# A change to a kernel

A Trainium2 kernel in Tile for eight cores. Each change is traced through the code before it is run; then its result is given, and at the end why.

## The inputs

From the reference program:

~~~python
D_MODEL = 1024
BATCH = 1
SEQ = 256
DEPTH = 2
RET_HEADS = 4
RET_DK = 64
RET_DV = 128
FOX_HEADS = 4
FOX_DH = 64
MEM_HEADS = 4
MEM_DH = 64
MEM_LEN = 256
D_MIX = RET_HEADS * RET_DV + FOX_HEADS * FOX_DH + MEM_HEADS * MEM_DH
RET_CHUNK = 128
Q_BLOCK = 128
D_FF = 2752
N_EXPERTS = 8
TOP_K = 2
ROPE_BASE = 10000.0
EPS = 1e-6
N_DENSE = (DEPTH + 1) // 2
N_MOE = DEPTH // 2
IN_SPLIT = (RET_HEADS * RET_DK, RET_HEADS * RET_DK, RET_HEADS * RET_DV, RET_HEADS * RET_DV,
            FOX_HEADS * FOX_DH, FOX_HEADS * FOX_DH, FOX_HEADS * FOX_DH, FOX_HEADS,
            MEM_HEADS * MEM_DH)
IN_COLS = sum(IN_SPLIT)
kernel_name = "hybrid_retention_fox_memory_moe_trunk"
_drawn_inputs = setup_float32
def setup_float32(seed: int = 0) -> dict:
    key = jax.random.key(0)
    ks = jax.random.split(key, 22)
    f32 = jnp.float32
    def w(k, shape, fan_in):
        return jax.random.normal(k, shape, f32) * (fan_in ** -0.5)
    def gain(k, shape):
        return 1.0 + 0.02 * jax.random.normal(k, shape, f32)
    return {
        "x": jax.random.normal(ks[0], (BATCH, SEQ, D_MODEL), f32),
        "mem": jax.random.normal(ks[1], (BATCH, MEM_LEN, D_MODEL), f32),
        "attn_norm_g": gain(ks[2], (DEPTH, D_MODEL)),
        "w_in": w(ks[3], (DEPTH, D_MODEL, IN_COLS), D_MODEL),
        "forget_bias": jax.random.uniform(ks[4], (DEPTH, FOX_HEADS), f32, minval=1.0, maxval=3.0),
        "fox_q_norm_g": gain(ks[5], (DEPTH, FOX_DH)),
        "fox_k_norm_g": gain(ks[6], (DEPTH, FOX_DH)),
        "mem_q_norm_g": gain(ks[7], (DEPTH, MEM_DH)),
        "mem_k_norm_g": gain(ks[8], (DEPTH, MEM_DH)),
        "mem_norm_g": gain(ks[9], (DEPTH, D_MODEL)),
        "w_mem_kv": w(ks[10], (DEPTH, D_MODEL, 2 * MEM_HEADS * MEM_DH), D_MODEL),
        "out_norm_g": gain(ks[11], (DEPTH, D_MIX)),
        "w_out": w(ks[12], (DEPTH, D_MIX, D_MODEL), D_MIX),
        "ffn_norm_g": gain(ks[13], (DEPTH, D_MODEL)),
        "dense_w_gate": w(ks[14], (N_DENSE, D_MODEL, D_FF), D_MODEL),
        "dense_w_up": w(ks[15], (N_DENSE, D_MODEL, D_FF), D_MODEL),
        "dense_w_down": w(ks[16], (N_DENSE, D_FF, D_MODEL), D_FF),
        "router_w": w(ks[17], (N_MOE, D_MODEL, N_EXPERTS), D_MODEL),
        "expert_w_gate": w(ks[18], (N_MOE, N_EXPERTS, D_MODEL, D_FF), D_MODEL),
        "expert_w_up": w(ks[19], (N_MOE, N_EXPERTS, D_MODEL, D_FF), D_MODEL),
        "expert_w_down": w(ks[20], (N_MOE, N_EXPERTS, D_FF, D_MODEL), D_FF),
    }
def setup_float32(seed=0):
    import zlib
    import numpy as np
    out = dict(_drawn_inputs(seed))
    spreads = {}
    factors = {'fox_k_norm_g': 4.857, 'mem_k_norm_g': 2.827}
    for name, (base, spread) in spreads.items():
        noise = np.random.default_rng([zlib.crc32(name.encode()), seed]).standard_normal(out[name].shape)
        drawn = base * np.exp(spread * noise) if base else spread * noise
        out[name] = __import__('jax').numpy.asarray(drawn.astype(out[name].dtype))
    for name, factor in factors.items():
        out[name] = (out[name] * factor).astype(out[name].dtype)
    return out
def setup_inputs():
    return {k: jnp.asarray(v).astype(jnp.bfloat16) for k, v in setup_float32(0).items()}
~~~

## The kernel

This version passes the check below. Parts that the changes do not touch are left out, as marked.

~~~python
import math
import ml_dtypes
import numpy as np
import concourse.bass as bass
from concourse import mybir
ALL = ("core_a", "core_b", "hbm")
F32 = mybir.dt.float32
F32R = mybir.dt.float32r
BF = mybir.dt.bfloat16
F16 = mybir.dt.float16
U32 = mybir.dt.uint32
I32 = mybir.dt.int32
AF = mybir.ActivationFunctionType
ALU = mybir.AluOpType
AX = mybir.AxisListType
ENG = mybir.EngineType
EPS = 1e-6
P = 128
DFF = 2752
FS = DFF // 8
def input_shard_spec():
    return {
        "w_out": (None, None, ALL),
        "dense_w_gate": (None, None, ALL),
        "dense_w_up": (None, None, ALL),
        "dense_w_down": (None, ALL, None),
        "expert_w_gate": (None, ALL, None, None),
        "expert_w_up": (None, ALL, None, None),
        "expert_w_down": (None, ALL, None, None),
    }
# ... lines 31 to 34 left out
    half = 32
# ... lines 36 to 44 left out
        for blk in range(2):
# ... lines 46 to 51 left out
def kernel(tc, ins, outs):
    nc = tc.nc
    pe, act, dve, pool, sp_ = nc.tensor, nc.scalar, nc.vector, nc.gpsimd, nc.sync
    bt_d, rp_d = [nc.inline_tensor(t, name=f"tab{i}") for i, t in enumerate(_tables())]
    with tc.sbuf_pool(name="w", bufs=1) as wp, tc.sbuf_pool(name="s", bufs=1) as sp, \
            tc.sbuf_pool(name="t", bufs=2) as tp, \
# ... lines 58 to 64 left out
        def U(shape, dt=BF, off=None):
            uid[0] += 1
            n = int(np.prod(shape[1:])) * (4 if dt in (F32, F32R) else 2)
            o = uoff[0] if off is None else off
            if off is None:
                uoff[0] += (n + 31) // 32 * 32
            return up.tile(shape, dt, name=f"u{uid[0]}", offset=o)
        def enter(name, off=0):
            scope[0] = name
            cnt[0] = 0
            aoff[0] = off
        def W(shape, dt=BF):
            uid[0] += 1
            return wp.tile(shape, dt, name=f"w{uid[0]}")
        def S(shape, dt=F32, off=None):
            cnt[0] += 1
            if scope[0] == "g":
                return sp.tile(shape, dt, name=f"{scope[0]}{cnt[0]}")
            n = int(np.prod(shape[1:])) * (2 if dt in (BF, F16) else 4)
            o = aoff[0] if off is None else off
            if off is None:
                aoff[0] += (n + 31) // 32 * 32
            return ap.tile(shape, dt, name=f"{scope[0]}{cnt[0]}", offset=o)
        def T(shape, dt=F32, tag="t", bufs=2):
            return tp.tile(shape, dt, name=tag, bufs=bufs)
        def PS(shape=None, dt=F32):
            return pp.tile(shape or [P, 512], dt, name="ps")
        def mm(out, lhsT, rhs, start=True, stop=True):
            pe.matmul(out, lhsT=lhsT, rhs=rhs, start=start, stop=stop)
        def warm(n):
            f = PS()
            for _ in range(n):
                mm(f[:], ident, zer[:])
        def rsqrt(out, in_, scale, bias):
            act.activation(out, in_, AF.Ln, scale=scale, bias=bias)
            act.activation(out, out, AF.Exp, scale=-0.5)
        def after(later, earlier):
            tc.add_manual_dep(later.ins, earlier.ins.name, mybir.DependencyInfo(mybir.DependencyClass.Sync, mybir.DependencyReason.DATA),
                              reason="bounds the prefetches in flight")
        x = ins["x"]
        uoff[0] = 10272 + 8192
        xrow = U([P, 2, 1024])
        act.dma_start(out=xrow[:], in_=x[0].rearrange("(b p) d -> p b d", p=P))
        iota, pcol = W([P, 256], F16), W([P, 1], F32)
        pool.iota(iota[:], [[-1, 256]], base=-1, channel_multiplier=0, allow_small_or_imprecise_dtypes=True)
        pool.iota(pcol[:], [[0, 1]], base=-1, channel_multiplier=-1, allow_small_or_imprecise_dtypes=True)
        zer = W([P, 512])
        dve.memset(zer[:], 0.0)
        vecA = W([8, P])
        act.dma_start(out=vecA[:], in_=ins["attn_norm_g"][0].rearrange("(k p) -> k p", p=P))
        vec = W([28, P])
        V_MEM, V_A, V_B, V_M = 0, 16, 18, 20
        pool.dma_start(out=vec[V_A:V_A + 2, 0:64], in_=ins["mem_q_norm_g"][:, :])
        pool.dma_start(out=vec[V_A:V_A + 2, 64:128], in_=ins["fox_q_norm_g"][:, :])
        pool.dma_start(out=vec[V_B:V_B + 2, 0:64], in_=ins["mem_k_norm_g"][:, :])
        pool.dma_start(out=vec[V_B:V_B + 2, 64:128], in_=ins["fox_k_norm_g"][:, :])
        pool.dma_start(out=vec[V_MEM:V_MEM + 16, :], in_=ins["mem_norm_g"].rearrange("l (k p) -> (l k) p", p=P))
        pool.dma_start(out=vec[V_M:V_M + 8, :], in_=ins["ffn_norm_g"][1].rearrange("(k p) -> k p", p=P))
        rope_t = W([64, 512], F16)
        act.dma_start(out=rope_t[:], in_=rp_d[:, :])
        pid = nc.partition_id()
        hd = pid // 2
        b128 = (pid % 2) * P
        fbr = W([1, 2])
        bt = W([P, 260])
        pool.dma_start(out=bt[:], in_=bt_d[bass.ds(pid, 1)].rearrange("o p n -> p (o n)"))
        pool.dma_start(out=fbr[:], in_=ins["forget_bias"][:, bass.ds(hd, 1)].rearrange("l o -> o l"))
        act.preload_act_table_set("natural_log_exp_and_others")
        ybr, ybx = S([P, 8, P], F16), S([P, 8, P], F16)
        xbuf = S([P, 8, 256], F16)
        pbuf = [S([8, 256], F32R) for _ in range(2)]
        lbuf = S([P, 8, 18], F32)
        rsbuf = S([P, 8, 256], F16)
        fin = xbuf[:].bitcast(BF).rearrange("p r f -> p (r f)").rearrange("p (h r c) -> p h r c", h=2, r=8)
        shared = [t[:] for t in [ybr, ybx, xbuf, lbuf, rsbuf] + pbuf]
        with tc.collective(replica_groups=[list(range(8))], shared_outs=shared, sems=15) as cc:
            sems = iter(cc.sems)
            def gather(dst, src, pat):
                s = next(sems)
                inc = cc.remote_dma_broadcast_einops(dst, src, remote_sem=s, repeat=pat)
                cc.wait_inc(s, inc, acquire=[dst])
            def a2a(dst, src):
                s = next(sems)
                inc = cc.remote_dma_broadcast_einops(dst, src, remote_sem=s, rearrange="R p S f -> S p R f")
                cc.wait_inc(s, inc, acquire=[dst])
            memrow = U([P, 2, 1024])
            vecL = W([7, P])
            V_FFN, V_ATT1, V_OR, V_OX = 0, 2, 3, 5
            pool.dma_start(out=vecL[V_OX:V_OX + 2, 0:64], in_=ins["out_norm_g"][:, bass.ds(hd * 64 + 512, 64)])
            pool.dma_start(out=vecL[V_OX:V_OX + 2, 64:128], in_=ins["out_norm_g"][:, bass.ds(hd * 64 + 768, 64)])
            pool.dma_start(out=vecL[V_OR:V_OR + 2, :], in_=ins["out_norm_g"][:, bass.ds(hd * P, P)])
            pool.dma_start(out=vecL[V_FFN:V_FFN + 2, :], in_=ins["ffn_norm_g"][:, bass.ds(pid * P, P)])
            pool.dma_start(out=vecL[V_ATT1:V_ATT1 + 1, :], in_=ins["attn_norm_g"][1:2, bass.ds(pid * P, P)])
            decay, cf = bt[:, 0:256].bitcast(F16), bt[:, 256:260].bitcast(F32)
            rw = W([P, 8])
            queue = []
            tick = W([1, 8])
            def ld(dst, src):
                queue.append((dst, src))
            def feed(n, gated=True):
                g = pool.memset(tick[:], 0.0) if gated else None
                for i, (dst, src) in enumerate(queue[:n]):
                    d = sp_.dma_start(out=dst, in_=src)
                    if gated and i == 0:
                        after(d, g)
                del queue[:n]
            def load_win(l, part):
                src = ins["w_in"][l]
                def lw(dst, off, n):
                    return ld(dst, src[:, bass.ds(off, n)].rearrange("(k p) c -> p k c", p=P))
                if part == 0:
                    a = U([P, 8, 320], off=0)
                    lw(a[:, :, 0:64], hd * 64 + 256, 64)
                    lw(a[:, :, 64:128], hd * 64 + 1792, 64)
                    lw(a[:, :, 128:192], hd * 64, 64)
                    lw(a[:, :, 192:256], hd * 64 + 1536, 64)
                    lw(a[:, :, 256:320], hd * 64 + 2308, 64)
                    return a
                if part == 1:
                    v = U([P, 8, 193], off=5120)
                    lw(v[:, :, 192:193], hd + 2304, 1)
                    lw(v[:, :, 0:128], hd * 128 + 512, 128)
                    lw(v[:, :, 128:192], hd * 64 + 2048, 64)
                    return v
                g = U([P, 8, 128], off=8224)
                lw(g[:], hd * 128 + 1024, 128)
                return g
            def load_wmem(l):
                m = W([P, 8, 128])
                src = ins["w_mem_kv"][l]
                for o in range(2):
                    ld(m[:, :, o * 64:o * 64 + 64], src[:, bass.ds(hd * 64 + o * 256, 64)].rearrange("(k p) c -> p k c", p=P))
                return m
            def load_wo(l):
                o = W([P, 8, P])
                ld(o[:, 0:4, :], ins["w_out"][l, 0:512].rearrange("(k p) d -> p k d", p=P))
                for i in range(2):
                    ld(o[i * 64:i * 64 + 64, 4:8, :], ins["w_out"][l, 512 + i * 256:768 + i * 256].rearrange("(k p) d -> p k d", p=64))
                return o
            wqk0 = load_win(0, 0)
            wm0 = load_wmem(0)
# ... lines 206 to 210 left out
            for dst, nm in ((dg, "dense_w_gate"), (du, "dense_w_up")):
                for h in range(2):
                    ld(dst[:, 4 * h:4 * h + 4, :], ins[nm][0, 512 * h:512 * h + 512].rearrange("(k p) f -> p k f", p=P))
            feed(2, False)
            sp_.dma_start(out=memrow[:], in_=ins["mem"][0].rearrange("(b p) d -> p b d", p=P))
            feed(9, False)
            sp_.dma_start(out=rw[:], in_=ins["router_w"][0][bass.ds(pid * P, P)])
            for k in range(3):
                n = min(P, FS - k * P)
                ld(dd[0:n, k, :], ins["dense_w_down"][0, k * P:k * P + n])
            wm1 = load_wmem(1)
            feed(99, False)
# ... lines 223 to 245 left out
            def squares(dst, row):
                for b in range(2):
                    junk = T([P, 1024], BF, tag="junk", bufs=1)
                    act.activation(junk[:], row[:, b, :], AF.Square, accum_out=dst[:, b:b + 1])
# ... lines 250 to 276 left out
            def mem_transposes():
                for k2 in range(2):
                    memp = PS([P, 4, 2, P], BF)
                    for k in range(4):
                        for b in range(2):
                            pe.transpose(memp[:, k, b, :], memrow[:, b, (k2 * 4 + k) * P:(k2 * 4 + k + 1) * P], ident)
                    if k2:
                        act.activation(memT[:, 4:8, :], memp[:].rearrange("p k b t -> p k (b t)"), AF.Copy)
                    else:
                        dve.tensor_copy(memT[:, 0:4, :], memp[:].rearrange("p k b t -> p k (b t)"))
            def squares_mem():
                junk = T([P, 1024], BF, tag="junk", bufs=1)
                act.activation(junk[:], memrow[:, 0, :], AF.Square, accum_out=mssq[:, 0:1])
                junk2 = U([P, 1024], off=10272 + 6144)
                dve.scalar_tensor_tensor(junk2[:], memrow[:, 1, :], 1.0, memrow[:, 1, :], ALU.mult, ALU.mult, accum_out=mssq[:, 1:2])
# ... lines 292 to 294 left out
            def small():
                pr, pv2 = PS(), PS([P, 64], BF)
                for b in range(2):
                    mm(pr[0:1, b * P:(b + 1) * P], ssq[:, b:b + 1], identf[:])
                act.activation(part0[:], pr[0:1, 0:256], AF.Copy)
                pe.transpose(pv2[:, 0:28], vec[:], ident[0:28, 0:28])
                dve.tensor_copy(vc[:], pv2[:, 0:28])
                dve.scalar_tensor_tensor(gg[:], vc[:, V_A:V_A + 2], 0.125, vc[:, V_B:V_B + 2], ALU.mult, ALU.mult)
            mpart = [S([1, 256], F32R)]
            wmg = [U([P, 8, 128], F16, off=10272 + 4096 + 2048 * l) for l in range(2)]
            def mem_gain(l, first):
                g = vc[:, V_MEM + 8 * l:V_MEM + 8 * l + 8].rearrange("p (k o) -> p k o", o=1).to_broadcast([P, 8, 64])
                for h in range(2):
                    (pool if h else first).tensor_tensor(wmg[l][:, :, h * 64:h * 64 + 64], (wm0, wm1)[l][:, :, h * 64:h * 64 + 64], g, ALU.mult)
            def mem_keys(l):
                wm = wmg[l]
                pk = PS()
                for k in range(8):
                    mm(pk[0:64, 0:256], wm[:, k, 0:64], memT[:, k, :], k == 0, k == 7)
                mm(pk[0:P, 256:512], c64[0:1, :], mpart[0][:], True, False)
                sq = T([64, 256], BF, tag="msq", bufs=1)
                act.activation(sq[:], pk[0:64, 0:256], AF.Square)
                return pk, sq
            def mem_values(l, pk, sq):
                wm = wmg[l]
                pvv = PS([P, 2, 64])
                for b in range(2):
                    for k in range(8):
                        mm(pvv[:, b, :], memT[:, k, b * P:(b + 1) * P], wm[:, k, 64:128], k == 0, k == 7)
                mm(pk[:, 256:512], onesb[0:64, :], sq[:], False, True)
                return pk, pvv
            def mem_finish(pk, pvv):
                f = T([64, 256], F32, tag="mf", bufs=1)
                rsqrt(f[:], pk[0:64, 256:512], 1.0 / 64, epsc[0:64, 1:2])
                mk, mv = W([64, 256], F16), W([P, 2, 64], F16)
                dve.tensor_tensor(mk[:], pk[0:64, 0:256], f[:], ALU.mult)
                for b in range(2):
                    dve.tensor_scalar(mv[:, b, :], pvv[:, b, :], rmem[:, b:b + 1], None, ALU.mult)
                return mk, mv
            def attention(l, xg, part, K, wqk, wv, wg, mem=None):
# ... lines 335 to 337 left out
                R = S([P, 132])
# ... lines 339 to 354 left out
                def forget():
                    for b in range(2):
                        for k in range(8):
                            mm(pz[:, b:b + 1], xg[:, k, b * P:(b + 1) * P], wv[:, k, 192:193], k == 0, k == 7)
# ... lines 359 to 371 left out
                else:
# ... lines 373 to 380 left out
                    mm(pfb[:, 0:2], onesf[0:1, :], fbf[:])
                def rope(ps, n, first):
                    t1, t2 = S([64, n]), S([64, n])
                    c, s = [rope_t[:, o:o + 256] if n == 256 else rope_t[:, bass.ds(b128 + o, n)] for o in (0, 256)]
                    dve.tensor_tensor(t1[:], ps[0:64, 0:n], c, ALU.mult)
                    dve.tensor_tensor(t2[0:32, :], ps[32:64, 0:n], s[32:64, :], ALU.mult)
                    dve.tensor_tensor(t2[32:64, :], ps[0:32, 0:n], s[0:32, :], ALU.mult)
                    out = S([64, n], F16)
                    pool.tensor_tensor(out[:], t1[:], t2[:], ALU.add)
                    return out
# ... lines 391 to 405 left out
                def values():
                    for b in range(2):
                        for k in range(8):
                            mm(pvv2[:, b, 0:192], xg[:, k, b * P:(b + 1) * P], wv[:, k, 0:192], k == 0, k == 7)
# ... lines 410 to 426 left out
                def decayed():
                    for b in range(2):
                        dve.scalar_tensor_tensor(pret[:, b * P:(b + 1) * P], pR[:, b * P:(b + 1) * P], rcol[b], decay[:, b * P:(b + 1) * P], ALU.mult, ALU.mult)
# ... lines 430 to 439 left out
                def scaled():
                    for b in range(2):
                        act.activation(vs[:, b, :], pvv2[:, b, 0:192], AF.Copy, scale=rcol[b])
# ... lines 443 to 447 left out
                def fox():
                    for i in range(2):
                        mm(pS[:, 0:256], lfh[:, i, 0:1].to_broadcast([P, P]), tri[:], False, False)
                        mm(pS[:, 128:256], lfh[:, i, 1:2].to_broadcast([P, P]), tri[:, 0:128], False, False)
                    mm(pS[:, 0:256], fqT[64:128, :], fkT[64:128, :], False, True)
# ... lines 453 to 456 left out
                def top(i, ps):
                    dve.tensor_reduce(nm[:, i:i + 1], ps[:, 0:256], AX.X, ALU.max, negate=True)
                    act.activation(prb[:, i, :], ps[:, 0:256], AF.Exp, bias=nm[:, i:i + 1])
                def weighted(i):
                    pT = PS([P, 2, P], F16)
                    for b in range(2):
                        pe.transpose(pT[:, b, :], prb[:, i, b * P:(b + 1) * P], identh[:])
                    dve.tensor_copy(prT[:, 2 * i:2 * i + 2, :], pT[:])
                    o = slice(64 * i, 64 * i + 64)
                    for b in range(2):
                        mm(px[o, 0:128], mv[:, b, :] if i else vs[:, b, 128:192], prT[:, 2 * i + b, :], b == 0, b == 1)
                    for b in range(2):
                        mm(pc[o, 0:128], onesb[:, 0:64], prT[:, 2 * i + b, :], b == 0, b == 1)
                order = (0, 1) if l == 0 else (1, 0)
                pg = PS()
                def gate():
                    for k in range(8):
                        mm(pg[:, 0:128], wg[:, k, :], xg[:, k, qs], k == 0, k == 7)
# ... lines 475 to 522 left out
            def out_proj(wo, xres, zero=(), hot=0):
# ... lines 524 to 534 left out
                return pss
            def push_x(i, pss, gcol):
                enter("px", 24576)
                xg, sq = S([P, 256], F16), S([P, 256], BF)
# ... lines 539 to 549 left out
                for b in range(2):
                    act.activation(xn[:, b * P:(b + 1) * P], pss[b][:, 0:128], AF.Copy)
                return xn
            attention(0, xg0, part0, 1, wqk0, wv0, wg0)
            wqk1 = load_win(1, 0)
            wv1 = load_win(1, 1)
            wg1 = load_win(1, 2)
            cols = [(512 * c, 512 if c < 4 else 704) for c in range(5)]
            eg, eu = [[W([P, 8, 512 if c < 4 else 768]) for c in range(5)] for _ in range(2)]
            for c, (o, w) in enumerate(cols):
                for k in range(0, 8, 2):
                    for dst, nm in ((eg, "expert_w_gate"), (eu, "expert_w_up")):
                        ld(dst[c][:, k:k + 2, 0:w], ins[nm][0, 0, k * P:(k + 2) * P, o:o + w].rearrange("(k p) f -> p k f", p=P))
            feed(3)
            xres = push_x(0, out_proj(wo0, xres, hot=4), vl[:, V_FFN:V_FFN + 1])
            feed(13)
            mem_gain(1, pool)
            warm(5)
            for dst in (eg, eu):
                pool.memset(dst[4][:, :, 704:768], 0.0)
            enter("ffn")
            aT = [S([P, 256], F16) for _ in range(3)]
            m8 = S([P, 8, 256], F16)
            R = S([P, 256])
            for t in range(3):
                n = min(P, FS - t * P)
                pg, pu = PS(), PS()
                for ps, w in ((pg, dg), (pu, du)):
                    for k in range(8):
                        mm(ps[0:n, 0:256], w[:, k, t * P:t * P + n], xbuf[:, k, :], k == 0, k == 7)
                    if t == 0 and ps is pg:
                        pr = PS()
                        mm(pr[:, 0:256], c1[:], pbuf[0][:])
# ... lines 583 to 587 left out
                dve.tensor_tensor(u1[0:n], pu[0:n, 0:256], R[0:n], ALU.mult)
                dve.tensor_tensor(aT[t][0:n, :], g1[0:n], u1[0:n], ALU.mult)
            act.preload_act_table_set("natural_log_exp_and_others")
            groups = [(0, 1), (2, 3), (4, 5), (6,), (7,)]
            pds = {}
            def dense_down(g, ts):
                if g not in pds:
                    pds[g] = PS([P, len(groups[g]), 256])
                for t in ts:
                    n = min(P, FS - t * P)
                    for j, m in enumerate(groups[g]):
                        mm(pds[g][:, j, :], dd[0:n, t, m * P:(m + 1) * P], aT[t][0:n, :], t == 0 and j == 0, t == 2 and m == groups[g][-1])
                if ts[-1] == 2:
                    m, e = groups[g][0], groups[g][-1] + 1
                    if g % 2:
                        dve.tensor_copy(m8[:, m:e, :], pds[g][:])
                    else:
                        act.activation(m8[:, m:e, :], pds[g][:], AF.Copy)
            dense_down(0, (0, 1))
            dense_down(1, (0, 1))
            dense_down(0, (2,))
            dense_down(1, (2,))
            for g in (2, 3, 4):
                dense_down(g, (0, 1, 2))
            a2a(rsbuf[:], m8[:])
            feed(4)
            pss = [PS(), PS()]
            for b in range(2):
                mm(pss[b][:, 0:128], identf[:], xres[:, b * P:(b + 1) * P], True, False)
            mk1 = mem_finish(*mem_values(1, *mem_keys(1)))
            warm(1)
            for b in range(2):
                for r in range(8):
                    mm(pss[b][:, 0:128], ident, rsbuf[:, r, b * P:(b + 1) * P], False, r == 7)
            xres = push_x(1, pss, vl[:, V_ATT1:V_ATT1 + 1])
            feed(17)
            warm(4)
            attention(1, xbuf, pbuf[1], 8, wqk1, wv1, wg1, mk1)
            ed = [[None] * 22 for _ in range(2)]
            for h in range(2):
                for i in range(22):
                    t = (i + 6) % 22
                    e = U([P, 512], off=t * 2048 + h * 1024)
                    n = min(P, DFF - t * P)
                    if t == 21:
                        pool.memset(e[64:128, :], 0.0)
                    ld(e[0:n, :], ins["expert_w_down"][0, 0, t * P:t * P + n, h * 512:h * 512 + 512])
                    ed[h][t] = e[:]
            feed(4)
            enter("l1")
            rwg = W([P, 8], F32)
            dve.tensor_scalar(rwg[:], rw[:], vl[:, V_FFN + 1:V_FFN + 2], None, ALU.mult)
            pidc = W([P, 1], F32)
            dve.tensor_copy(pidc[:], cf[:, 0:1])
            gu = [PS([P, 2, 256]) for _ in range(4)]
            prs = [PS([P, P]) for _ in range(2)]
            for b in range(2):
                mm(prs[b][:], xres[:, b * P:(b + 1) * P], identf[:], True, False)
            pts = out_proj(wo1, xres, gu)
            xT, sqT = S([P, 256]), S([P, 256], BF)
            for b in range(2):
                bs = slice(b * P, (b + 1) * P)
                dve.tensor_copy(xT[:, bs], pts[b][:, 0:128])
                act.activation(sqT[:, bs], xT[:, bs], AF.Square)
            def rows1(b):
                for i, yb in enumerate((ybr, ybx)):
                    for h in range(4):
                        mm(prs[b][:], yb[:, 2 * h + b, :], wo1[:, 4 * i + h, :], False, i == 1 and h == 3)
            lp = S([P, 2, 9])
            xr = S([P, 2, P], F16)
            rows1(0)
            pl = PS([P, 2, 9])
            for b in range(2):
                mm(pl[:, b, 0:8], xT[:, b * P:(b + 1) * P], rwg[:])
            for b in range(2):
                mm(pl[:, b, 8:9], sqT[:, b * P:(b + 1) * P], onesb[:, 0:1])
            act.activation(xr[:, 0, :], prs[0][:], AF.Copy)
            dve.tensor_copy(lp[:], pl[:])
            gather(lbuf[:], lp[:].rearrange("p b f -> p (b f)"), "R p f -> S p R f")
            rows1(1)
            act.activation(xr[:, 1, :], prs[1][:], AF.Copy)
            gather(xbuf[:], xr[:].rearrange("p b d -> p (b d)"), "R p f -> S p R f")
            feed(len(queue))
            warm(3)
            enter("mo")
            yT = [S([P, 2, 256], F16) for _ in range(4)]
            for y in yT:
                pool.memset(y[:], 0.0)
            xall = xbuf[:].rearrange("p r (b d) -> p r b d", b=2)
            ls = S([P, 2, 9])
            dve.tensor_reduce(ls[:].rearrange("p b f -> p (b f)"), lbuf[:].rearrange("p r f -> p f r"), AX.X, ALU.add)
            rr = S([P, 2])
            rsqrt(rr[:], ls[:, :, 8], 1.0 / 1024, epsc[:, 0:1])
            act.preload_act_table_set("silu_and_others")
            mx = S([P, 2, 8])
            ix = S([P, 2, 8], U32)
            for b in range(2):
                dve.max_with_indices(mx[:, b, :], ix[:, b, :], ls[:, b, 0:8])
            eq = S([P, 2, 2])
            dve.tensor_scalar(eq[:], ix[:, :, 0:2], pidc[:], None, ALU.is_equal)
            sel = S([P, 2], F16)
            dve.tensor_tensor(sel[:], eq[:, :, 0], eq[:, :, 1], ALU.add)
            rs = S([P, 2])
            dve.tensor_tensor(rs[:], sel[:], rr[:], ALU.mult)
            pc = PS([P, 4])
            mm(pc[:, 2:3], tri[:, P:256], sel[:, 0:1], True, False)
            mm(pc[:, 2:3], tri[:, P:256], sel[:, 1:2], False, True)
            mm(pc[:, 0:1], tri[:, 0:P], sel[:, 0:1])
            mm(pc[:, 1:2], tri[:, P:256], sel[:, 0:1], True, False)
            mm(pc[:, 1:2], tri[:, 0:P], sel[:, 1:2], False, True)
            warm(2)
            ne = S([P, 1], mybir.dt.int32)
            dve.tensor_scalar(ne[:], pc[:, 2:3], -1.0, 1.0, ALU.mult, ALU.max)
            regs = {}
            def load_n(eng):
                n = eng.value_load(ne[0:1, 0:1], min_val=1, max_val=256)
                regs[eng] = [eng.shape_register(i) for i in range(3)]
                eng.move_shape(regs[eng][0:1], [[(1, n)]])
                return n
            def load_more(eng):
                n = eng.value_load(ne2[0:1, 0:1], min_val=1, max_val=128)
                if eng is pe:
                    eng.move_shape(regs[eng][1:2], [[(1, n)]])
                else:
                    eng.move_shape(regs[eng][1:2], [[(1, n), (P, 2)]])
                    eng.move_shape(regs[eng][2:3], [[(1, nv[eng]), (256, 2)]])
            nv = {e: load_n(e) for e in (pe, act)}
            def dyn(eng, a, i=0):
                return a.shape_from_register(regs[eng][i])
            pos = S([P, 3])
            dve.tensor_copy(pos[:], pc[:, 0:3])
            Pr = S([P, 2, 256], BF)
            for b in range(2):
                dve.tensor_scalar(Pr[:, b, :], iota[:], pos[:, b:b + 1], rs[:, b:b + 1], ALU.is_equal, ALU.mult)
            nv[dve] = load_n(dve)
            def copy(eng, out, in_, scale=None):
                if eng is act:
                    act.activation(out, in_, AF.Copy, scale=1.0 if scale is None else scale)
                elif scale is None:
                    dve.tensor_copy(out, in_)
                else:
                    dve.tensor_scalar(out, in_, scale, None, ALU.mult)
            hgo = aoff[0]
            hg = [S([P, 256], BF) for _ in range(8)]
            for k in range(8):
                ph = PS()
                for b in range(2):
                    mm(dyn(pe, ph[:, 0:256]), xall[:, k, b, :], dyn(pe, Pr[:, b, :]), b == 0, b == 1)
                eng = dve if k % 2 else act
                copy(eng, dyn(eng, hg[k][:]), dyn(eng, ph[:, 0:256]), gM[:, k:k + 1])
            ne1, ne2 = S([P, 1]), S([P, 1], mybir.dt.int32)
            dve.tensor_scalar(ne1[:], pos[:, 2:3], -128.5, 127.0, ALU.is_lt, ALU.mult)
            dve.tensor_scalar(ne2[:], ne1[:], 1.0, None, ALU.add)
            aT = [S([P, 2, 256], BF) for _ in range(11)]
            PwT = S([P, 2, 256], F16)
            xout = W([P, 2, P], F16)
            xf = xbuf[:].rearrange("p r f -> p (r f)")
            for t2 in range(11):
                pg, pu = gu[t2 % 2], gu[2 + t2 % 2]
                for j in range(2):
                    t = t2 * 2 + j
                    c = min(t // 4, 4)
                    for ps, w in ((pg, eg[c]), (pu, eu[c])):
                        for k in range(8):
                            mm(dyn(pe, ps[:, j, :]), w[:, k, (t - 4 * c) * P:(t - 4 * c + 1) * P], dyn(pe, hg[k][:]), k == 0, k == 7)
                s1 = T([P, 2, 256], F16, tag="s2")
                act.activation(s1[:], pg[:], AF.Silu)
                dve.tensor_tensor(aT[t2][:], s1[:], pu[:], ALU.mult)
                if t2 == 1:
                    dl = S([P, 2])
                    dve.tensor_tensor(dl[:], mx[:, :, 1], mx[:, :, 0], ALU.subtract)
                    dve.tensor_tensor(dl[:], dl[:], rr[:], ALU.mult)
                    wt = S([P, 2, 2])
                    act.activation(dl[:], dl[:], AF.Tanh, scale=0.5)
                if t2 == 2:
                    dve.tensor_scalar(wt[:, :, 0], dl[:], -0.5, 0.5, ALU.mult, ALU.add)
                    dve.tensor_scalar(wt[:, :, 1], dl[:], 0.5, 0.5, ALU.mult, ALU.add)
                    dve.tensor_tensor(wt[:], wt[:], eq[:], ALU.mult)
                    wc = S([P, 2])
                    dve.tensor_tensor(wc[:], wt[:, :, 0], wt[:, :, 1], ALU.add)
                    Pw = S([P, 2, 256], F16)
                    for b in range(2):
                        dve.tensor_scalar(Pw[:, b, :], iota[:], pos[:, b:b + 1], wc[:, b:b + 1], ALU.is_equal, ALU.mult)
                    for h in range(2):
                        dve.tensor_copy(xout[:, h, :], xf[:, bass.ds(h * 1024 + (pid % 4) * 256 + (pid // 4) * P, P)])
                if t2 == 6:
                    for eng in (pe, act, dve):
                        load_more(eng)
                if t2 == 4:
                    pw = PS([P, 2, 256], F16)
                    for sb in range(2):
                        for b in range(2):
                            pe.transpose(pw[:, sb, b * P:(b + 1) * P], Pw[:, b, sb * P:(sb + 1) * P], identh[:])
                    act.activation(PwT[:], pw[:], AF.Copy)
            m8 = [S([P, 2, 4, P], F16, off=hgo + 2048 * h) for h in range(2)]
            half = [rsbuf[:, 4 * h:4 * h + 4, :].rearrange("p a (b d) -> p (a b) d", b=2) for h in range(2)]
            pd = {}
            def down(h, ts):
                for i, t in ts:
                    for q in range(2):
                        if i == 0:
                            pd[2 * h + q] = PS([P, 2, 256])
                        for j in range(2):
                            m = 2 * q + j
                            mm(dyn(pe, pd[2 * h + q][:, j, :]), ed[h][t][:, m * P:(m + 1) * P], dyn(pe, aT[t // 2][:, t % 2, :]),
                               i == 0 and j == 0, i == 21 and j == 1)
            def rows(u, e0):
                copy(e0, dyn(e0, yT[u][:], 2), dyn(e0, pd[u][:], 2))
                pT, pU = PS([P, 2, P], F16), PS([P, 2, P])
                for i in range(2):
                    pe.transpose(pT[:, i, :], yT[u][:, i, 0:P], identh[:])
                for i in range(2):
                    mm(dyn(pe, pU[:, i, :], 1), yT[u][:, i, P:256], dyn(pe, ident, 1), i == 0, i == 1)
                y0, y1 = S([P, 2, P], BF), S([P, 2, P], BF)
                copy(e0, y0[:], pT[:])
                copy(e0, dyn(e0, y1[:], 1), dyn(e0, pU[:], 1))
                return y0, y1
            def scatter(u, ys, e0):
                y0, y1 = ys
                po = PS([P, 2, 2, P])
                for b in range(2):
                    mm(po[:, b].rearrange("p n d -> p (n d)"), PwT[:, 0, b * P:(b + 1) * P], y0[:].rearrange("p n d -> p (n d)"), True, False)
                    for i in range(2):
                        mm(dyn(pe, po[:, b, i, :], 1), PwT[:, 1, b * P:(b + 1) * P], dyn(pe, y1[:, i, :], 1), False, i == 1)
                copy(e0, m8[u // 2][:, :, 2 * (u % 2):2 * (u % 2) + 2, :], po[:])
            first = list(enumerate([(i + 6) % 20 for i in range(20)] + [20, 21]))
            second = list(enumerate((i + 6) % 22 for i in range(22)))
            down(0, first)
            down(1, second[:4])
            ys = [rows(0, act), rows(1, dve)]
            down(1, second[4:12])
            scatter(0, ys[0], act)
            scatter(1, ys[1], dve)
            a2a(half[0], m8[0][:].rearrange("p b q d -> p (b q) d"))
            down(1, second[12:])
            ys = [rows(2, act), rows(3, dve)]
            scatter(2, ys[0], act)
            scatter(3, ys[1], dve)
            pss = [PS([P, P]) for _ in range(2)]
            for h in range(2):
                mm(pss[h][:], identh[:], xout[:, h, :], True, False)
            fo = [S([P, P], BF) for _ in range(2)]
            s1, f0, f1 = [next(sems) for _ in range(3)]
            i1 = cc.remote_dma_broadcast_einops(half[1], m8[1][:].rearrange("p b q d -> p (b q) d"), remote_sem=s1, rearrange="R p S f -> S p R f")
            for r in range(8):
                mm(pss[0][:], identh[:], half[0][:, r, :], False, r == 7)
            dve.tensor_copy(fo[0][:], pss[0][:])
            j0 = cc.remote_dma_broadcast_einops(fin[:, 0], fo[0][:], remote_sem=f0, repeat="R p f -> S p R f")
            cc.wait_inc(s1, i1, acquire=[half[1]])
            rest_ = S([P, P], F16)
            dve.tensor_tensor(rest_[:], half[1][:, 6, :], half[1][:, 7, :], ALU.add)
            for r in range(6):
                mm(pss[1][:], identh[:], half[1][:, r, :], False, r == 5)
            dve.tensor_tensor(fo[1][:], pss[1][:], rest_[:], ALU.add)
            j1 = cc.remote_dma_broadcast_einops(fin[:, 1], fo[1][:], remote_sem=f1, repeat="R p f -> S p R f")
            cc.wait_inc(f0, j0, acquire=[fin[:, 0]])
            cc.wait_inc(f1, j1, acquire=[fin[:, 1]])
            for h in range(2):
                eng = act if h else nc.sync
                eng.dma_start(out=outs[0][0, :, h * 512:(h + 1) * 512].rearrange("(b p) d -> p b d", p=P),
                              in_=fin[:, h].rearrange("p (b q) c -> p b (q c)", b=2))
~~~

## The check

Each version is built for the chip and then run in the instruction-level simulator with its race detector on. The run must end, and the outputs must be finite and agree with the reference within bounds. A version can fail by a data race, a semaphore race, a deadlock, NaN or inf, wrong values, a read of memory that it has not written, or a refusal by the build. The simulator fills memory that was never written with NaN and refuses most reads of bytes that still belong to an earlier tile. Tile gives a tile its slot at its first write; tiles of one tag take their slots in the order in which the code first writes them, while other ready work may be reordered; a deadlock over slots is found when the kernel is built.

## Change 1, to the kernel above

~~~diff
--- before.py
+++ after.py
@@ -135,7 +135,11 @@
         pbuf = [S([8, 256], F32R) for _ in range(2)]
         lbuf = S([P, 8, 18], F32)
         rsbuf = S([P, 8, 256], F16)
-        fin = xbuf[:].bitcast(BF).rearrange("p r f -> p (r f)").rearrange("p (h r c) -> p h r c", h=2, r=8)
+        dcol, qc = (768, 256), (192, 64)
+        def parts(t):
+            f = t.rearrange("p r f -> p (r f)")
+            return f[:, 0:1536].rearrange("p (r c) -> p r c", r=8), f[:, 1536:2048].rearrange("p (r c) -> p r c", r=8)
+        fin = parts(xbuf[:].bitcast(BF))
         shared = [t[:] for t in [ybr, ybx, xbuf, lbuf, rsbuf] + pbuf]
         with tc.collective(replica_groups=[list(range(8))], shared_outs=shared, sems=15) as cc:
             sems = iter(cc.sems)
@@ -624,16 +628,28 @@
             warm(4)
             attention(1, xbuf, pbuf[1], 8, wqk1, wv1, wg1, mk1)
             ed = [[None] * 22 for _ in range(2)]
-            for h in range(2):
-                for i in range(22):
-                    t = (i + 6) % 22
-                    e = U([P, 512], off=t * 2048 + h * 1024)
-                    n = min(P, DFF - t * P)
-                    if t == 21:
-                        pool.memset(e[64:128, :], 0.0)
-                    ld(e[0:n, :], ins["expert_w_down"][0, 0, t * P:t * P + n, h * 512:h * 512 + 512])
-                    ed[h][t] = e[:]
-            feed(4)
+            src = ins["expert_w_down"][0, 0]
+            for i in range(22):
+                t = (i + 7) % 22
+                e = U([P, 768], off=t * 1536)
+                n = min(P, DFF - t * P)
+                if t == 21:
+                    pool.memset(e[64:128, :], 0.0)
+                ld(e[0:n, :], src[t * P:t * P + n, 0:768])
+                ed[0][t] = e[:]
+            for i in range(11):
+                t = (2 * i + 6) % 22
+                e = U([P, 2, 256], off=33792 + t * 512)
+                if t == 20:
+                    pool.memset(e[64:128, 1, :], 0.0)
+                    for k in range(2):
+                        n = min(P, DFF - (t + k) * P)
+                        ld(e[0:n, k, :], src[(t + k) * P:(t + k) * P + n, 768:1024])
+                else:
+                    ld(e[:], src[t * P:(t + 2) * P, 768:1024].rearrange("(k p) d -> p k d", p=P))
+                for k in range(2):
+                    ed[1][t + k] = e[:, k, :]
+            feed(3)
             enter("l1")
             rwg = W([P, 8], F32)
             dve.tensor_scalar(rwg[:], rw[:], vl[:, V_FFN + 1:V_FFN + 2], None, ALU.mult)
@@ -668,7 +684,7 @@
             act.activation(xr[:, 1, :], prs[1][:], AF.Copy)
             gather(xbuf[:], xr[:].rearrange("p b d -> p (b d)"), "R p f -> S p R f")
             feed(len(queue))
-            warm(3)
+            warm(10)
             enter("mo")
             yT = [S([P, 2, 256], F16) for _ in range(4)]
             for y in yT:
@@ -695,7 +711,7 @@
             mm(pc[:, 0:1], tri[:, 0:P], sel[:, 0:1])
             mm(pc[:, 1:2], tri[:, P:256], sel[:, 0:1], True, False)
             mm(pc[:, 1:2], tri[:, 0:P], sel[:, 1:2], False, True)
-            warm(2)
+            warm(4)
             ne = S([P, 1], mybir.dt.int32)
             dve.tensor_scalar(ne[:], pc[:, 2:3], -1.0, 1.0, ALU.mult, ALU.max)
             regs = {}
@@ -705,10 +721,12 @@
                 eng.move_shape(regs[eng][0:1], [[(1, n)]])
                 return n
             def load_more(eng):
-                n = eng.value_load(ne2[0:1, 0:1], min_val=1, max_val=128)
                 if eng is pe:
-                    eng.move_shape(regs[eng][1:2], [[(1, n)]])
+                    v = eng.value_load(new[0:1, 0:1], min_val=2, max_val=1025)
+                    eng.move_shape(regs[eng][1:2], [[(1, (v % 2) * 127 + 1)]])
+                    eng.move_shape(regs[eng][2:3], [[(1, v // 2)]])
                 else:
+                    n = eng.value_load(ne2[0:1, 0:1], min_val=1, max_val=128)
                     eng.move_shape(regs[eng][1:2], [[(1, n), (P, 2)]])
                     eng.move_shape(regs[eng][2:3], [[(1, nv[eng]), (256, 2)]])
             nv = {e: load_n(e) for e in (pe, act)}
@@ -738,9 +756,15 @@
             ne1, ne2 = S([P, 1]), S([P, 1], mybir.dt.int32)
             dve.tensor_scalar(ne1[:], pos[:, 2:3], -128.5, 127.0, ALU.is_lt, ALU.mult)
             dve.tensor_scalar(ne2[:], ne1[:], 1.0, None, ALU.add)
+            nw, new = S([P, 1]), S([P, 1], mybir.dt.int32)
+            dve.tensor_scalar(nw[:], pos[:, 2:3], 6.0, 600.0, ALU.mult, ALU.add)
+            dve.tensor_scalar(nw[:], nw[:], 512.0, 1.0, ALU.min, ALU.max)
+            nf = S([P, 1])
+            dve.tensor_scalar(nf[:], pos[:, 2:3], -128.5, None, ALU.is_lt)
+            dve.scalar_tensor_tensor(new[:], nw[:], 2.0, nf[:], ALU.mult, ALU.add)
             aT = [S([P, 2, 256], BF) for _ in range(11)]
             PwT = S([P, 2, 256], F16)
-            xout = W([P, 2, P], F16)
+            xout = W([P, 256], F16)
             xf = xbuf[:].rearrange("p r f -> p (r f)")
             for t2 in range(11):
                 pg, pu = gu[t2 % 2], gu[2 + t2 % 2]
@@ -768,8 +792,11 @@
                     Pw = S([P, 2, 256], F16)
                     for b in range(2):
                         dve.tensor_scalar(Pw[:, b, :], iota[:], pos[:, b:b + 1], wc[:, b:b + 1], ALU.is_equal, ALU.mult)
-                    for h in range(2):
-                        dve.tensor_copy(xout[:, h, :], xf[:, bass.ds(h * 1024 + (pid % 4) * 256 + (pid // 4) * P, P)])
+                    for e in (3, 0, 1, 2):
+                        blk = (pid % 4) * 3 + e if e < 3 else (pid % 4) + 12
+                        pool.tensor_copy(xout[:, e * 64:e * 64 + 64], xf[:, bass.ds((blk // 2) * 256 + (blk % 2) * 64 + (pid // 4) * P, 64)])
+                if t2 == 5:
+                    dve.tensor_copy(wc[:, 0:1], xout[:, 191:192])
                 if t2 == 6:
                     for eng in (pe, act, dve):
                         load_more(eng)
@@ -779,20 +806,30 @@
                         for b in range(2):
                             pe.transpose(pw[:, sb, b * P:(b + 1) * P], Pw[:, b, sb * P:(sb + 1) * P], identh[:])
                     act.activation(PwT[:], pw[:], AF.Copy)
-            m8 = [S([P, 2, 4, P], F16, off=hgo + 2048 * h) for h in range(2)]
-            half = [rsbuf[:, 4 * h:4 * h + 4, :].rearrange("p a (b d) -> p (a b) d", b=2) for h in range(2)]
+            m8 = [S([P, 2, n], F16, off=hgo + o) for n, o in zip(dcol, (0, 3072))]
+            half = parts(rsbuf[:])
             pd = {}
             def down(h, ts):
                 for i, t in ts:
-                    for q in range(2):
-                        if i == 0:
-                            pd[2 * h + q] = PS([P, 2, 256])
+                    for u in ((0, 1, 2), (3,))[h]:
+                        if u not in pd:
+                            pd[u] = PS([P, 2, 256])
                         for j in range(2):
-                            m = 2 * q + j
-                            mm(dyn(pe, pd[2 * h + q][:, j, :]), ed[h][t][:, m * P:(m + 1) * P], dyn(pe, aT[t // 2][:, t % 2, :]),
+                            m = 2 * (u % 3) + j
+                            mm(dyn(pe, pd[u][:, j, :]), ed[h][t][:, m * P:(m + 1) * P], dyn(pe, aT[t // 2][:, t % 2, :]),
                                i == 0 and j == 0, i == 21 and j == 1)
-            def rows(u, e0):
-                copy(e0, dyn(e0, yT[u][:], 2), dyn(e0, pd[u][:], 2))
+                    if h == 0 and 17 <= i < 21:
+                        if 3 not in pd:
+                            pd[3] = PS([P, 2, 256])
+                        mm(dyn(pe, pd[3][:].rearrange("p j n -> p (j n)")[0:128], 2), zer[:, 0:128], dyn(pe, zer[:], 2))
+            def send(h, s):
+                return cc.remote_dma_broadcast_einops(half[h], m8[h][:].rearrange("p b (q d) -> p (b q) d", q=4), remote_sem=s, rearrange="R p S f -> S p R f")
+            def rows(u, e0, e1):
+                if e0 is e1:
+                    copy(e0, dyn(e0, yT[u][:], 2), dyn(e0, pd[u][:], 2))
+                else:
+                    for i, e in enumerate((e0, e1)):
+                        copy(e, dyn(e, yT[u][:, i, :]), dyn(e, pd[u][:, i, :]))
                 pT, pU = PS([P, 2, P], F16), PS([P, 2, P])
                 for i in range(2):
                     pe.transpose(pT[:, i, :], yT[u][:, i, 0:P], identh[:])
@@ -800,49 +837,76 @@
                     mm(dyn(pe, pU[:, i, :], 1), yT[u][:, i, P:256], dyn(pe, ident, 1), i == 0, i == 1)
                 y0, y1 = S([P, 2, P], BF), S([P, 2, P], BF)
                 copy(e0, y0[:], pT[:])
-                copy(e0, dyn(e0, y1[:], 1), dyn(e0, pU[:], 1))
+                copy(e1, dyn(e1, y1[:], 1), dyn(e1, pU[:], 1))
                 return y0, y1
-            def scatter(u, ys, e0):
+            def scatter(u, ys, es):
                 y0, y1 = ys
-                po = PS([P, 2, 2, P])
-                for b in range(2):
-                    mm(po[:, b].rearrange("p n d -> p (n d)"), PwT[:, 0, b * P:(b + 1) * P], y0[:].rearrange("p n d -> p (n d)"), True, False)
+                po = [PS([P, 2, P]), PS([P, 2, P])] if u > 1 else [PS([P, 2, 2, P])]
+                pb = [po[0][:], po[1][:]] if u > 1 else [po[0][:, b] for b in range(2)]
+                o = m8[u // 3][:, :, 256 * (u % 3):256 * (u % 3) + 256]
+                for b in range(2):
+                    mm(pb[b].rearrange("p n d -> p (n d)"), PwT[:, 0, b * P:(b + 1) * P], y0[:].rearrange("p n d -> p (n d)"), True, False)
                     for i in range(2):
-                        mm(dyn(pe, po[:, b, i, :], 1), PwT[:, 1, b * P:(b + 1) * P], dyn(pe, y1[:, i, :], 1), False, i == 1)
-                copy(e0, m8[u // 2][:, :, 2 * (u % 2):2 * (u % 2) + 2, :], po[:])
-            first = list(enumerate([(i + 6) % 20 for i in range(20)] + [20, 21]))
+                        mm(dyn(pe, pb[b][:, i, :], 1), PwT[:, 1, b * P:(b + 1) * P], dyn(pe, y1[:, i, :], 1), False, i == 1)
+                    if u > 1:
+                        copy(es[b], o[:, b, :], pb[b].rearrange("p n d -> p (n d)"))
+                if u < 2:
+                    copy(es, o, po[0][:].rearrange("p b n d -> p b (n d)"))
+            def last(u):
+                es = (act, dve)
+                for i, e in enumerate(es):
+                    copy(e, dyn(e, yT[u][:, i, :]), dyn(e, pd[u][:, i, :]))
+                pT, pU = [PS([P, P], F16) for _ in es], PS([P, 2, P])
+                for i in range(2):
+                    pe.transpose(pT[i][:], yT[u][:, i, 0:P], identh[:])
+                for i in range(2):
+                    mm(dyn(pe, pU[:, i, :], 1), yT[u][:, i, P:256], dyn(pe, ident, 1), i == 0, i == 1)
+                y0, y1 = [S([P, P], BF) for _ in es], S([P, 2, P], BF)
+                for i, e in enumerate(es):
+                    copy(e, y0[i][:], pT[i][:])
+                copy(act, dyn(act, y1[:], 1), dyn(act, pU[:], 1))
+                po = [PS([P, 2, P]) for _ in es]
+                for i in range(2):
+                    for b in range(2):
+                        mm(po[i][:, b, :], PwT[:, 0, b * P:(b + 1) * P], y0[i][:], b == 0, False)
+                for i, e in enumerate(es):
+                    for b in range(2):
+                        mm(dyn(pe, po[i][:, b, :], 1), PwT[:, 1, b * P:(b + 1) * P], dyn(pe, y1[:, i, :], 1), False, b == 1)
+                    copy(e, m8[1][:, :, i * P:(i + 1) * P], po[i][:])
+            first = list(enumerate([(i + 7) % 20 for i in range(20)] + [20, 21]))
             second = list(enumerate((i + 6) % 22 for i in range(22)))
             down(0, first)
             down(1, second[:4])
-            ys = [rows(0, act), rows(1, dve)]
-            down(1, second[4:12])
+            ys = [rows(0, act, act), rows(1, dve, dve)]
+            down(1, second[4:6])
+            ys.append(rows(2, act, dve))
             scatter(0, ys[0], act)
             scatter(1, ys[1], dve)
-            a2a(half[0], m8[0][:].rearrange("p b q d -> p (b q) d"))
-            down(1, second[12:])
-            ys = [rows(2, act), rows(3, dve)]
-            scatter(2, ys[0], act)
-            scatter(3, ys[1], dve)
-            pss = [PS([P, P]) for _ in range(2)]
+            down(1, second[6:10])
+            scatter(2, ys[2], (act, dve))
+            s0, s1, f0, f1 = [next(sems) for _ in range(4)]
+            cc.wait_inc(s0, send(0, s0), acquire=[half[0]])
+            down(1, second[10:])
+            last(3)
+            pss = [PS([P, n]) for n in qc]
             for h in range(2):
-                mm(pss[h][:], identh[:], xout[:, h, :], True, False)
-            fo = [S([P, P], BF) for _ in range(2)]
-            s1, f0, f1 = [next(sems) for _ in range(3)]
-            i1 = cc.remote_dma_broadcast_einops(half[1], m8[1][:].rearrange("p b q d -> p (b q) d"), remote_sem=s1, rearrange="R p S f -> S p R f")
+                mm(pss[h][:], identh[:], xout[:, h * 192:h * 192 + qc[h]], True, False)
+            fo = [S([P, n], BF) for n in qc]
+            i1 = send(1, s1)
             for r in range(8):
                 mm(pss[0][:], identh[:], half[0][:, r, :], False, r == 7)
             dve.tensor_copy(fo[0][:], pss[0][:])
-            j0 = cc.remote_dma_broadcast_einops(fin[:, 0], fo[0][:], remote_sem=f0, repeat="R p f -> S p R f")
+            j0 = cc.remote_dma_broadcast_einops(fin[0], fo[0][:], remote_sem=f0, repeat="R p f -> S p R f")
             cc.wait_inc(s1, i1, acquire=[half[1]])
-            rest_ = S([P, P], F16)
+            rest_ = S([P, 64], F16)
             dve.tensor_tensor(rest_[:], half[1][:, 6, :], half[1][:, 7, :], ALU.add)
             for r in range(6):
                 mm(pss[1][:], identh[:], half[1][:, r, :], False, r == 5)
             dve.tensor_tensor(fo[1][:], pss[1][:], rest_[:], ALU.add)
-            j1 = cc.remote_dma_broadcast_einops(fin[:, 1], fo[1][:], remote_sem=f1, repeat="R p f -> S p R f")
-            cc.wait_inc(f0, j0, acquire=[fin[:, 0]])
-            cc.wait_inc(f1, j1, acquire=[fin[:, 1]])
+            j1 = cc.remote_dma_broadcast_einops(fin[1], fo[1][:], remote_sem=f1, repeat="R p f -> S p R f")
+            cc.wait_inc(f0, j0, acquire=[fin[0]])
+            cc.wait_inc(f1, j1, acquire=[fin[1]])
             for h in range(2):
                 eng = act if h else nc.sync
-                eng.dma_start(out=outs[0][0, :, h * 512:(h + 1) * 512].rearrange("(b p) d -> p b d", p=P),
-                              in_=fin[:, h].rearrange("p (b q) c -> p b (q c)", b=2))
+                eng.dma_start(out=outs[0][0, :, h * 768:h * 768 + dcol[h]].rearrange("(b p) d -> p b d", p=P),
+                              in_=fin[h].rearrange("p (b q) c -> p b (q c)", b=2))
~~~

### Trace

1. Hunks in diff order.
 - `fin` becomes a pair of views of `xbuf` through `parts`: columns 0:1536 and 1536:2048.
 - `ed` is re-laid in the U arena as 22 tiles [P,768] and 11 tiles [P,2,256]; `feed(4)` becomes `feed(3)`.
 - `warm(3)` becomes 10 and `warm(2)` becomes 4, each on one "ps" tile.
 - `load_more` for `pe` reads `new` and sets shape registers 1 and 2.
 - `nw`, `new`, `nf` are added; `xout` becomes [P,256].
 - The `xout` copies move from DVE to Pool, and a DVE read of `xout` is added at `t2 == 5`.
 - `m8`, `half` and `down` split 768/256; zero matmuls go to `pd[3]`.
 - `rows` and `scatter` take two engines; `last` is new; the tail is resized and reordered; the `a2a` becomes `send` plus `wait_inc`.

2. The U arena. `off=t*1536` with t=21 spans 32256..33792. `off=33792+t*512` with t=0 begins at 33792, and t=20 spans 44032..45056. The old end was 21·2048+1024+1024 = 45056, so the arena does not grow. The first load, t=7, covers 10752..12288, above `wg1` (8224..10272). t=6 covers 9216..10752 and overlaps `wg1`, but comes last of the wide loads, after `attention(1, ...)` in code; its dependence is on reads that need no later SP load from this list.

3. Unwritten rows of `ed`? For t=21, n=2752−2688=64: rows 0:64 are loaded and `e[64:128, :]` is memset. For the pair t=20, k=0 has n=128 and k=1 has n=64, with `e[64:128, 1, :]` memset. The ordinary pair loads [128,2,256] into `e[:]`. `(2*i+6)%22` gives 6,8,...,20,0,2,4, so all evens occur and every `ed[1][t]` exists. The queue gains 22+10+2=34 entries; `feed(len(queue))` empties it.

4. The packed count. `pos[:,2]` is −n (since `ne` takes it times −1). n=10: 540, clipped to 512; n=64: 216; n=200: −600, clipped to 1. Doubled plus `nf` this runs from 2 to 1025, matching `min_val=2, max_val=1025`. `v % 2` is 1 only when n≥129, giving 128, else 1, as `ne2` does. `v // 2` lies in 1..512. Those are SBUF-only DVE operands, and `new` is written before `load_more` at `t2 == 6`. Three shape registers already exist per engine.

5. Zero matmuls. At i=17..20 of `first`, `pd[3]` is created and written with up to 512 fp32 columns, exactly one 2 KiB bank, from `zer`. Could zeros or their bits spoil `down(1)`? Its first matmul has i==0, j==0, start, which clears the whole bank's bits; j=1 then overwrites. All are PE instructions on one bank, and the Trainium skill's PSUM page says matmuls start and complete in program order. Register 2 of `pe` is set at `t2 == 6`, earlier than `down`.

6. Column arithmetic. u=0,1,2 gives m=0..5 of the 768-wide `ed[0]`; u=3 gives m=0,1 of `ed[1]`. `m8[0]` takes 2·768·2=3072 bytes at `hgo`, `m8[1]` 1024 at `hgo+3072`; `hg` held 8·512=4096. `send` cuts `(q d)` with q=4 to [P,8,192] and [P,8,64], equal to `half`. Core S gets b=S//4, q=S%4. The output view `(b q) c -> b (q c)` puts q·192+c at columns 0:768 and q·64+c at 768:1024.

7. `xout` indices. For e<3, blk=(pid%4)·3+e; pid=7, e=2 gives blk 11, offset 5·256+64+128=1472. For e=3, pid=7: blk 15, offset 1984, ending at 2048. Rank 7's b=1 block starts at 1920, second half 1984: correct column 960. The destinations 0:192 and 192:256 agree with `xout[:, h * 192:h * 192 + qc[h]]`. Pool reads and writes only SBUF.

8. Can a peer write `fin[0]` into `xbuf` while Pool still copies from it? A peer sends `fin[0]` only after its sum over all `half[0]`, which needs this core's `send(0, s0)`. That send reads `m8[0]`, which does not depend on `xout`, so the question is real: removing the DVE copies removed an order. The added `dve.tensor_copy(wc[:, 0:1], xout[:, 191:192])` reads bytes 128:192's tile part, written by e=2, the last in `(3, 0, 1, 2)`. Each Pool core handles its share in order, so completion of e=2 on all cores means the earlier reads ended. DVE is strict FIFO; the `aT` products of t2=6..10, which feed `m8[0]`, are written after this copy in code. The copies are issued three trips earlier, and DVE's own later work for `scatter(1, ...)` depends on the final `aT`. The chain closes unless the scheduler delays a small ready copy past the whole remainder.

9. `wc` being overwritten: its readers are the `Pw` instructions at `t2 == 2`, DVE too, before the overwrite. No later line reads it.

10. PSUM slots, in first-write order: `gu` 4, then `pd` 0..3 make eight if one bank each is the pool (its size is left out). `gu` is released by ACT and DVE reads of earlier matmuls. Next come pT/pU for u=0,1,2, `po`, then `last`. Each tile's release needs a copy depending only on PE work already placed before it, so no cycle forms. `pd[0]` and `pd[1]` are read by `rows` without needing a later slot.

11. Banks shared by two engines: in `rows(2, act, dve)` and `last`, ACT reads `pd[u][:, 0, :]` while DVE reads `pd[u][:, 1, :]` of one bank. That would collide on the chip if unordered; Tile orders two engines on one bank of one tensor. `pT` and `po` in `last` are separate tiles.

12. Accumulation in `last`. `po[i]`, b=0 start clears the bank; b=1 has clear bits and overwrites; the four second-half matmuls (width 1 or 128) add to columns already written. In `scatter(2)` each `pb[b]` has its own bank. For u<2, b=1's start clears bits of b=0 only after b=0's group ended. With n≤128 only column 0 of `y1` is written, and `dyn(pe, y1[:, i, :], 1)` reads only that. In `yT` the n-column copy lies over the memset.

13. Semaphores: the old `a2a` took one plus three; now four by `next(sems)`. `s0`, `s1`, `f0`, `f1` each have one send and one wait. S bytes: `y0`/`y1` stay 4096 in all, `fo` 512, `rest_` falls by 128, the three new scalars add 96.

14. Tail shapes: `pss` is [P,192] and [P,64]; `half[h][:, r, :]` and `fo[h]` match. `fin[h]` is [P,8,192] or [P,8,64], matching the broadcast.

15. Weighing. No certain fault appeared. The riskiest new access is Pool's read of `xbuf` against peers' `fin[0]` writes, closed by `dve.tensor_copy(wc[:, 0:1], xout[:, 191:192])`; a scheduler moving that line late would be a data race, the only real residue. The forecast is that the version passes.

Verdict before the run: it passes the check (chance of passing: 81 in 100).

### Result

The version passed the check.

## Why change 1 passed

A near version failed with a data race:

~~~text
concourse.bass_interp.WorkerRaceCondition: Worker process crashed during simulation: 1 (exit code 1), 2 (exit code 1), 3 (exit code 1), 4 (exit code 1), 5 (exit code 1), 6 (exit code 1)
Worker 1 raised bass_rust.RaceCondition: Multi-core race on g3_147: prior op issued by core 0, current op issued by core 1 (detected on core 0)
WRITE(g3_147) without proper synchronization with prior op READ(g3_147) which is core 0 Pool instruction #50, but this WRITE is only synchronized with core 0 Pool instructions through #46.
[cut]
~~~

From that version to this one:

~~~diff
--- before.py
+++ after.py
@@ -793,7 +793,9 @@
                     for b in range(2):
                         dve.tensor_scalar(Pw[:, b, :], iota[:], pos[:, b:b + 1], wc[:, b:b + 1], ALU.is_equal, ALU.mult)
-                    for e in range(4):
+                    for e in (3, 0, 1, 2):
                         blk = (pid % 4) * 3 + e if e < 3 else (pid % 4) + 12
                         pool.tensor_copy(xout[:, e * 64:e * 64 + 64], xf[:, bass.ds((blk // 2) * 256 + (blk % 2) * 64 + (pid // 4) * P, 64)])
+                if t2 == 5:
+                    dve.tensor_copy(wc[:, 0:1], xout[:, 191:192])
                 if t2 == 6:
                     for eng in (pe, act, dve):
~~~

`xout` is filled by Pool reads of `xbuf` (name `g3`), and later peers push `fin[0]` and `fin[1]` into the same tile. A peer may push `fin[0]` once it has summed `half[0]`, which needs this core's `send(0, s0)`. That send reads `m8[0]`, which does not depend on `xout`, and `cc.wait_inc` holds no engine by itself: this core's later accesses of `half[0]` wait for the count. The near version had no other link: the message says core 1's WRITE to `g3_147` is "only synchronized with core 0 Pool instructions through #46", while the READ is Pool #50. The message does not name the line, but the only lines that differ are the four `xout` copies and a DVE read of their result, so the unordered READ is one of those copies.

The passing version adds `dve.tensor_copy(wc[:, 0:1], xout[:, 191:192])`. Column 191 is written by e=2, and `(3, 0, 1, 2)` puts e=2 last, so the DVE read waits for the end of the Pool series. The skill's PSUM page calls the VectorE queue strict FIFO. Later DVE work, the `aT` products and the `dve` copies into `m8[0]`, therefore stands behind it, and the send behind that. So every push of `fin` from a peer follows all four reads. The deciding rule comes from the message: a remote write must be ordered after the local read.

On a chip. No chip run of this version is shown, and a pass in the simulator leaves that open.

The trace in hindsight. The forecast was right. Step 8 decided it: it found the `fin` write against Pool's read and closed it by the added DVE copy, the line whose absence failed in the near run. Its doubt about a scheduler moving that copy late is settled for this build.
False in step 4: "this runs from 2 to 1025"; `nf` is 1 only for n≥129, where `nw` is 1, so the top is 512·2 = 1024 and the odd value is 3.
False in step 8: "bytes 128:192"; these are columns of an F16 tile, bytes 256:384, which leaves its conclusion as it was.
False in step 10: "in first-write order: `gu` 4, then `pd` 0..3"; `pl`, `pc`, `ph` and `pw` come between in the code. That step also rested on the left-out pool size; the pass settles that no slot cycle arose.

To carry over. When a copy out of a buffer that peers later overwrite moves to another engine, check that this core's send, which releases the peers, still waits for the last such read. If one dependent read is the only link, check that it touches what the last copy writes.
